# First-layer norm and transpose hand-off between the Scalar, Vector and Tensor engines, and the PSUM pair rotation of the pool mixer's matmul jobs

A Trainium2 kernel in raw Bass, reviewed for correctness before it was run.

## The reference

~~~python
import math
import jax, jax.numpy as jnp
from jax import lax
import numpy as np
D_MODEL = 1024
BATCH = 1
SEQ = 1024
DEPTH = 2
N_MIXERS = 3
EPS = 1e-6
NEG_BIG = -1e30
POOL_WINDOWS = (2, 4, 8, 16)
POOL_WIDTH = 2 * D_MODEL
POOL_GROUP = POOL_WIDTH // len(POOL_WINDOWS)
ATT_GROUPS = ((128, 1), (512, 4), (2048, 16))
ATT_HEAD_DIM = 128
ATT_HEADS = D_MODEL // ATT_HEAD_DIM
ATT_WIDTH = ATT_HEADS * ATT_HEAD_DIM
ROPE_DIM = ATT_HEAD_DIM // 4
ROPE_THETA = 500000.0
RET_HEADS = 4
RET_QK_DIM = D_MODEL // RET_HEADS
RET_V_DIM = 2 * D_MODEL // RET_HEADS
RET_QK = RET_HEADS * RET_QK_DIM
RET_V = RET_HEADS * RET_V_DIM
RET_CHUNK = 128
RET_THETA = 10000.0
RET_DECAY_BASE = 5.0
N_POOL_LAYERS = len(range(0, DEPTH, N_MIXERS))
N_ATT_LAYERS = len(range(1, DEPTH, N_MIXERS))
N_RET_LAYERS = len(range(2, DEPTH, N_MIXERS))
kernel_name = "hybrid_pool_dilattn_retention_encoder"
F32 = jnp.float32
def rms_norm(x, w):
    x32 = x.astype(F32)
    y = x32 * lax.rsqrt(jnp.mean(x32 * x32, axis=-1, keepdims=True) + EPS)
    return (y * w.astype(F32)).astype(x.dtype)
def rotary(x, pos, rot_dim, theta):
    half = rot_dim // 2
    inv_freq = 1.0 / (theta ** (jnp.arange(half, dtype=F32) * 2.0 / rot_dim))
    ang = pos.astype(F32)[:, None] * inv_freq[None, :]
    cos = jnp.cos(ang)[None, :, None, :]
    sin = jnp.sin(ang)[None, :, None, :]
    xr = x[..., :rot_dim].astype(F32)
    x1, x2 = xr[..., :half], xr[..., half:]
    rot = jnp.concatenate([x1 * cos - x2 * sin, x2 * cos + x1 * sin], axis=-1).astype(x.dtype)
    return jnp.concatenate([rot, x[..., rot_dim:]], axis=-1)
def centred_window_mean(u, window):
    B, S, C = u.shape
    cs = jnp.concatenate([jnp.zeros((B, 1, C), F32), jnp.cumsum(u.astype(F32), axis=1)], axis=1)
    t = jnp.arange(S)
    lo = jnp.clip(t - window // 2, 0, S)
    hi = jnp.clip(t - window // 2 + window, 0, S)
    count = (hi - lo).astype(F32)
    return (cs[:, hi] - cs[:, lo]) / count[None, :, None]
def pool_mixer(h, w_in, w_group, scale, w_out):
    B, S, _ = h.shape
    proj = h @ w_in
    u, gate = proj[..., :POOL_WIDTH], proj[..., POOL_WIDTH:]
    ug = u.reshape(B, S, len(POOL_WINDOWS), POOL_GROUP)
    pooled = jnp.stack([centred_window_mean(ug[:, :, g], w) for g, w in enumerate(POOL_WINDOWS)], axis=2)
    diff = (pooled - ug.astype(F32)).astype(h.dtype)
    mixed = jnp.einsum('bsgc,gcd->bsgd', diff, w_group).reshape(B, S, POOL_WIDTH) * scale
    return (mixed * jax.nn.silu(gate)) @ w_out
def dilated_window_attention(q, k, v, dilation, n_side):
    B, S, H, Dh = q.shape
    blk = n_side
    seg = dilation * blk
    Sp = -(-S // seg) * seg
    nblk = Sp // seg
    def to_sub(t):
        t = jnp.pad(t, ((0, 0), (0, Sp - S), (0, 0), (0, 0)))
        return t.reshape(B, nblk, blk, dilation, H, Dh).transpose(0, 3, 1, 2, 4, 5)
    def band(t):
        tp = jnp.pad(t, ((0, 0), (0, 0), (1, 1), (0, 0), (0, 0), (0, 0)))
        return jnp.concatenate([tp[:, :, :-2], tp[:, :, 1:-1], tp[:, :, 2:]], axis=3)
    qb = to_sub(q)
    kw, vw = band(to_sub(k)), band(to_sub(v))
    r = jnp.arange(dilation)[:, None, None]
    bidx = jnp.arange(nblk)[None, :, None]
    c = jnp.arange(3 * blk)
    key_sub = (bidx - 1) * blk + c[None, None, :]
    key_pos = key_sub * dilation + r
    key_ok = (key_sub >= 0) & (key_pos < S)
    offs = c[None, :] - blk - jnp.arange(blk)[:, None]
    band_ok = jnp.abs(offs) <= n_side
    mask = key_ok[:, :, None, :] & band_ok[None, None]
    scores = jnp.einsum('brnqhe,brnkhe->brnhqk', qb, kw).astype(F32) * (Dh ** -0.5)
    scores = jnp.where(mask[None, :, :, None], scores, NEG_BIG)
    m = jnp.max(scores, axis=-1, keepdims=True)
    p = jnp.exp(scores - m)
    den = jnp.sum(p, axis=-1, keepdims=True)
    o = jnp.einsum('brnhqk,brnkhe->brnhqe', p, vw.astype(F32)) / den
    lse = (m + jnp.log(den))[..., 0]
    o = o.transpose(0, 2, 4, 1, 3, 5).reshape(B, Sp, H, Dh)[:, :S]
    lse = lse.transpose(0, 2, 4, 1, 3).reshape(B, Sp, H)[:, :S]
    return o, lse
def dilated_attention_mixer(h, w_in, q_norm, k_norm, w_out):
    B, S, _ = h.shape
    n_g = len(ATT_GROUPS)
    proj = h @ w_in
    qkv = proj[..., :3 * n_g * ATT_WIDTH].reshape(B, S, n_g, 3, ATT_HEADS, ATT_HEAD_DIM)
    gate = proj[..., 3 * n_g * ATT_WIDTH:]
    pos = jnp.arange(S)
    outs, lses = [], []
    for g, (window, dil) in enumerate(ATT_GROUPS):
        q = rotary(rms_norm(qkv[:, :, g, 0], q_norm[g]), pos, ROPE_DIM, ROPE_THETA)
        k = rotary(rms_norm(qkv[:, :, g, 1], k_norm[g]), pos, ROPE_DIM, ROPE_THETA)
        o, lse = dilated_window_attention(q, k, qkv[:, :, g, 2], dil, window // (2 * dil))
        outs.append(o)
        lses.append(lse)
    weights = jax.nn.softmax(jnp.stack(lses, axis=0), axis=0)
    o = jnp.einsum('gbsh,gbshe->bshe', weights, jnp.stack(outs, axis=0))
    y = o.reshape(B, S, ATT_WIDTH).astype(h.dtype) * jax.nn.silu(gate)
    return y @ w_out
def retention_scan(q, k, v, log_gamma, include_diag):
    B, S, H, dk = q.shape
    dv = v.shape[-1]
    C = RET_CHUNK
    N = S // C
    def chunks(t):
        return t.astype(F32).reshape(B, N, C, H, t.shape[-1]).transpose(1, 0, 3, 2, 4)
    qc, kc, vc = chunks(q), chunks(k), chunks(v)
    i = jnp.arange(C, dtype=F32)
    diff = i[:, None] - i[None, :]
    keep = (diff >= 0) if include_diag else (diff > 0)
    inner_decay = jnp.where(keep[None], jnp.exp(jnp.where(keep, diff, 0.0)[None] * log_gamma[:, None, None]), 0.0)
    q_decay = jnp.exp((i + 1.0)[None, :] * log_gamma[:, None])[..., None]
    k_decay = jnp.exp((C - 1.0 - i)[None, :] * log_gamma[:, None])[..., None]
    chunk_decay = jnp.exp(C * log_gamma)[:, None, None]
    def step(state, inp):
        qi, ki, vi = inp
        inner = jnp.einsum('bhqd,bhkd->bhqk', qi, ki) * inner_decay
        out = jnp.einsum('bhqk,bhkv->bhqv', inner, vi) + jnp.einsum('bhqd,bhdv->bhqv', qi * q_decay, state)
        state = state * chunk_decay + jnp.einsum('bhkd,bhkv->bhdv', ki * k_decay, vi)
        return state, out
    _, out = lax.scan(step, jnp.zeros((B, H, dk, dv), F32), (qc, kc, vc))
    return out.transpose(1, 0, 3, 2, 4).reshape(B, S, H, dv)
def retention_mixer(h, w_in, decay_exp, w_out):
    B, S, _ = h.shape
    proj = h @ w_in
    qf, kf, qb, kb, v, gate = jnp.split(proj, [RET_QK, 2 * RET_QK, 3 * RET_QK, 4 * RET_QK, 4 * RET_QK + RET_V], axis=-1)
    pos = jnp.arange(S)
    scale = RET_QK_DIM ** -0.5
    def rot(t):
        return rotary(t.reshape(B, S, RET_HEADS, RET_QK_DIM), pos, RET_QK_DIM, RET_THETA)
    vh = v.reshape(B, S, RET_HEADS, RET_V_DIM)
    log_gamma = jnp.log1p(-jnp.exp2(-decay_exp.astype(F32)))
    fwd = retention_scan(rot(qf), rot(kf) * scale, vh, log_gamma[0], True)
    bwd = retention_scan(rot(qb)[:, ::-1], (rot(kb) * scale)[:, ::-1], vh[:, ::-1], log_gamma[1], False)[:, ::-1]
    y = fwd + bwd
    y = y * lax.rsqrt(jnp.mean(y * y, axis=-1, keepdims=True) + EPS)
    y = y.reshape(B, S, RET_V).astype(h.dtype) * jax.nn.silu(gate)
    return y @ w_out
def setup_inputs(seed: int = 0) -> dict:
    key = jax.random.key(seed)
    ks = jax.random.split(key, 20)
    n_g = len(ATT_GROUPS)
    def dense(k, shape, fan_in):
        return jax.random.normal(k, shape, F32) * (fan_in ** -0.5)
    def gain(k, shape):
        return 1.0 + 0.02 * jax.random.normal(k, shape, F32)
    x = jax.random.normal(ks[0], (BATCH, SEQ, D_MODEL), F32)
    pool_norm = gain(ks[1], (N_POOL_LAYERS, D_MODEL))
    pool_w_in = dense(ks[2], (N_POOL_LAYERS, D_MODEL, 2 * POOL_WIDTH), D_MODEL)
    pool_w_group = dense(ks[3], (N_POOL_LAYERS, len(POOL_WINDOWS), POOL_GROUP, POOL_GROUP), POOL_GROUP)
    pool_scale = gain(ks[4], (N_POOL_LAYERS, POOL_WIDTH))
    pool_w_out = dense(ks[5], (N_POOL_LAYERS, POOL_WIDTH, D_MODEL), POOL_WIDTH)
    att_norm = gain(ks[6], (N_ATT_LAYERS, D_MODEL))
    att_w_in = dense(ks[7], (N_ATT_LAYERS, D_MODEL, 3 * n_g * ATT_WIDTH + ATT_WIDTH), D_MODEL)
    att_q_norm = gain(ks[8], (N_ATT_LAYERS, n_g, ATT_HEAD_DIM))
    att_k_norm = gain(ks[9], (N_ATT_LAYERS, n_g, ATT_HEAD_DIM))
    att_w_out = dense(ks[10], (N_ATT_LAYERS, ATT_WIDTH, D_MODEL), ATT_WIDTH)
    ret_norm = gain(ks[11], (N_RET_LAYERS, D_MODEL))
    ret_w_in = dense(ks[12], (N_RET_LAYERS, D_MODEL, 4 * RET_QK + 2 * RET_V), D_MODEL)
    ret_decay = (RET_DECAY_BASE + jnp.arange(RET_HEADS, dtype=F32))[None, None, :] \
        + 0.1 * jax.random.normal(ks[13], (N_RET_LAYERS, 2, RET_HEADS), F32)
    ret_w_out = dense(ks[14], (N_RET_LAYERS, RET_V, D_MODEL), RET_V)
    return {"x": x,
            "pool_norm": pool_norm, "pool_w_in": pool_w_in, "pool_w_group": pool_w_group,
            "pool_scale": pool_scale, "pool_w_out": pool_w_out,
            "att_norm": att_norm, "att_w_in": att_w_in, "att_q_norm": att_q_norm,
            "att_k_norm": att_k_norm, "att_w_out": att_w_out,
            "ret_norm": ret_norm, "ret_w_in": ret_w_in, "ret_decay": ret_decay, "ret_w_out": ret_w_out}
def reference(x, pool_norm, pool_w_in, pool_w_group, pool_scale, pool_w_out,
              att_norm, att_w_in, att_q_norm, att_k_norm, att_w_out,
              ret_norm, ret_w_in, ret_decay, ret_w_out):
    for layer in range(DEPTH):
        kind, idx = layer % N_MIXERS, layer // N_MIXERS
        if kind == 0:
            h = rms_norm(x, pool_norm[idx])
            x = x + pool_mixer(h, pool_w_in[idx], pool_w_group[idx], pool_scale[idx], pool_w_out[idx])
        elif kind == 1:
            h = rms_norm(x, att_norm[idx])
            x = x + dilated_attention_mixer(h, att_w_in[idx], att_q_norm[idx], att_k_norm[idx], att_w_out[idx])
        else:
            h = rms_norm(x, ret_norm[idx])
            x = x + retention_mixer(h, ret_w_in[idx], ret_decay[idx], ret_w_out[idx])
    return x
_drawn_inputs = setup_inputs
def setup_inputs(seed=0):
    import zlib
    import numpy as np
    out = dict(_drawn_inputs(seed))
    spreads = {}
    factors = {'pool_norm': 3.948,
     'pool_scale': 6.204,
     'att_norm': 8.0,
     'att_q_norm': 8.0,
     'att_k_norm': 8.0}
    for name, (base, spread) in spreads.items():
        noise = np.random.default_rng([zlib.crc32(name.encode()), seed]).standard_normal(out[name].shape)
        drawn = base * np.exp(spread * noise) if base else spread * noise
        out[name] = __import__('jax').numpy.asarray(drawn.astype(out[name].dtype))
    for name, factor in factors.items():
        out[name] = (out[name] * factor).astype(out[name].dtype)
    return out
~~~

## The kernel before

This version failed with a data race:

~~~text
PsumBankConflict: PSUM bank conflict (core 0): Activation READ(pair3) and the earlier DVE READ(pair3) both use PSUM bank 6, partitions 0-31, and nothing orders them: the earlier instruction is DVE instruction #4 and engine Activation is only synchronized with DVE instructions through #2. Two engines may not access one 2048-byte PSUM bank within the same 32-partition quadrant at the same time, reads included and whether or not their bytes overlap (here partitions 0-127 on DVE and 0-127 on Activation): the bank is one single-ported RAM per partition and the hardware does not arbitrate. On trn2 the NEFF runs to completion and NRT reports TRAINIUM_NC_ERROR_TYPE_PSUM_COLLISION (NRT_EXEC_COMPLETED_WITH_ERR, code 1004), a colliding read can return corrupted data and a colliding Activation or DVE write is mostly dropped; measured for every pairing of a PE write, an Activation read or write and a DVE read or write in one block, clean across quadrants and across banks. Order the two with a semaphore wait, or put them on different banks. (neuron-cc's scheduler fences such pairs, in a pass concourse does not run; Tile serializes the accesses to each PSUM bank.)
Prior Instruction I-11475 : DVE TensorTensor wait:S[hhi_done]>=1 out=[dt.float32r@hTl_set+1088:[[9792, 128], [1088, 8], [1, 128]]] in=[dt.float32@pair3_set:[[1024, 128], [1, 1024]], dt.float32@hTh_set+1088:[[9792, 128], [1088, 8], [1, 128]]] op=AluOpType.subtract  update:S[hlo_done]++1
[cut]
~~~

Parts that the change does not touch are left out, as marked.

~~~python
from contextlib import ExitStack
import concourse.bass as bass
from concourse import mybir
F32 = mybir.dt.float32
F32R = mybir.dt.float32r
I32 = mybir.dt.int32
ALU = mybir.AluOpType
ACT = mybir.ActivationFunctionType
AX_X = mybir.AxisListType.X
P = 128
EPS = 1e-6
ROPE = 32
SIDE = 64
STRIDE = (1, 4, 8)
RES = STRIDE[-1]
WINDOWS = (2, 4, 8, 16)
PAD = 8
def encoder_program(nc, x, pool_norm, pool_w_in, pool_w_group, pool_scale, pool_w_out, att_norm, att_w_in,
                    att_q_norm, att_k_norm, att_w_out, ident_d, mask0_d, mask1_d, mask2_d, cos_d, sin_d,
                    edge_d, out):
    T, D = x.shape[1], x.shape[2]
    TB, KD = T // P, D // P
    PW = pool_w_out.shape[1]
    NG = len(WINDOWS)
    GB = PW // NG // P
    HD = P
    H = D // HD
    NA = 3
    HALF = 4
    SCALE = float(HD) ** -0.5
    TPAD = T + SIDE
    KW = T + 2 * SIDE
    NCHUNK = (H // HALF) * NA
    Q, K, V, G, Z = range(5)
    CHUNKS = ((0, 0), (1, 0), (0, 1), (0, 2), (1, 1), (1, 2))
    PARTS = []
# ... lines 37 to 44 left out
    x1_d = nc.dram_tensor("x1_spill", (T, D), F32, kind="Internal").ap()
    x2_d = nc.dram_tensor("x2_spill", (TB, P, D), F32, kind="Internal").ap()
    u0_d = nc.dram_tensor("u0_spill", (H // HALF, T, HALF * HD), F32, kind="Internal").ap()
    u1_d = nc.dram_tensor("u1_spill", (H // HALF, TB, P, HALF * HD), F32, kind="Internal").ap()
    d_d = nc.dram_tensor("diff_spill", (PW // P, P, T), F32, kind="Internal").ap()
    g_d = nc.dram_tensor("gate_spill", (PW // P, P, T), F32, kind="Internal").ap()
    st_d = nc.dram_tensor("stat_spill", (H // HALF, T, 2 * HALF), F32, kind="Internal").ap()
# ... lines 52 to 54 left out
    unit_of = {}
    def add(key, src, k, n):
        unit_of[key] = len(units)
        units.append((src, k, n))
    PLAIN = [("U", 0, c) for c in range(GB)]
    u_couples = [("U", g, h) for g in range(1, NG) for h in range(GB // 2)]
    g_couples = [("G", g, h) for g in range(NG) for h in range(GB // 2)]
    COUPLES = [k for both in zip(g_couples, u_couples) for k in both] + g_couples[len(u_couples):]
    NCOUPLE, NPROD = len(COUPLES), 7
# ... lines 64 to 67 left out
    NPLAIN = len(units)
# ... lines 69 to 71 left out
    LATER = len(units)
# ... lines 73 to 93 left out
    NU = len(units)
# ... lines 95 to 106 left out
    with ctx:
        def sb(name, shape, dt, stack=ctx):
            return stack.enter_context(nc.sbuf_tensor(name, shape, dt))
        sems = {}
        def sem(name):
            if name not in sems:
                sems[name] = ctx.enter_context(nc.semaphore(name))
# ... lines 114 to 117 left out
        with ExitStack() as spare:
            spare.enter_context(nc.sbuf_tensor("rows_h", [P, KD + 1, TPAD], F32))
# ... lines 120 to 122 left out
        with ExitStack() as spare:
            spare.enter_context(nc.sbuf_tensor("row0", [P, TPAD], F32))
            diff1 = sb("diff1", [P, 2, GB, T], F32R, spare)
            spare.enter_context(nc.sbuf_tensor("row1", [P, 1600], F32))
# ... lines 127 to 139 left out
        with ExitStack() as l0:
# ... lines 141 to 151 left out
            l0.enter_context(nc.sbuf_tensor("gap2", [P, 64], F32))
            with ExitStack() as spare:
                ttwo = sb("ttwo", [P, KD, T], F32R, spare)
            xs = sb("xs", [P, TB, D], F32, l0)
            bufU = sb("bufU", [P, T + 2 * PAD], F32, l0)
# ... lines 157 to 197 left out
        pair = [ctx.enter_context(nc.psum_tensor(f"pair{i}", [P, 1024], F32)) for i in range(4)]
# ... lines 199 to 204 left out
        def wview(u, lo):
            src, k, n = units[u]
            return ring(u)[:, 1 if lo else 0, :].rearrange("p (k c) -> p k c", k=k)
        def product_view(n, i, lo):
# ... lines 209 to 218 left out
        sq_done, xn_done = sem("sq_done"), sem("xn_done")
        xt_half, hhi_half, hlo_half = sem("xt_half"), sem("hhi_half"), sem("hlo_half")
        xt_done, hhi_done, hlo_done, hpad_done = sem("xt_done"), sem("hhi_done"), sem("hlo_done"), sem("hpad_done")
        u_done, g_done, m_done, o_done = sem("u_done"), sem("g_done"), sem("m_done"), sem("o_done")
        u_copied, d_ready, dhi_done, diff_done = sem("u_copied"), sem("d_ready"), sem("dhi_done"), sem("diff_done")
        whole_set, t_sum, t_hi, t_lo = sem("whole_set"), sem("t_sum"), sem("t_hi"), sem("t_lo")
        s_sum, prod_done, kept, c_added, c21_done = (sem("s_sum"), sem("prod_done"), sem("kept"), sem("c_added"),
                                                     sem("c21_done"))
# ... lines 227 to 236 left out
            sem("s_done"), sem("masked"), sem("p_done"), sem("ptr_done"), sem("pt_ready"), sem("pv_done"),
            sem("u_evac"))
        u_out = [sem(f"u_out{i}") for i in range(4)]
        st_out, st0_in, uin = sem("st_out"), sem("st0_in"), [sem("uin0"), sem("uin1")]
        hi_moved, lo_moved = sem("hi_moved"), sem("lo_moved")
        f_sub, f_exp, f_ready, merged = sem("f_sub"), sem("f_exp"), sem("f_ready"), sem("merged")
        th_done, gate_ready, y_ready = sem("th_done"), sem("gate_ready"), sem("y_ready")
        yt_done, yhi_done, ylo_done = sem("yt_done"), sem("yhi_done"), sem("ylo_done")
        out_ready = sem("out_ready")
        x1_in = [sem(f"x1_in{i}") for i in range(4)]
        out_sent = [sem(f"out_sent{i}") for i in range(4)]
        dve_step, table_loaded = sem("dve_step"), sem("table_loaded")
        jobs = [("M", 0, 0)]
        for g in range(NG):
            jobs += [("M", g, 1), ("M", g, 2)] + [("O", g, 0, tb) for tb in range(TB)] + [("M", g, 3)]
            if g < NG - 1:
                jobs.append(("M", g + 1, 0))
            jobs += [("O", g, 1, tb) for tb in range(TB)]
        pair_of = {j: (n + 2) % 4 for n, j in enumerate(jobs)}
        for n, j in enumerate(jobs[-TB:]):
            pair_of[j] = n % 3
        users = [None] * 4
        before = {}
        for j in jobs:
            before[j] = users[pair_of[j]]
            users[pair_of[j]] = j
        before["x"] = users[3]
        for n, j in enumerate(PLAIN):
            pair_of[j] = n % 4
        def couple_banks(n):
            return [bank(i + (4 if n % 2 else 0)) for i in range(3)]
        def released(job):
            kind, g = job[0], job[1]
            if kind == "M":
                return z_ready, GB * g + job[2] + 1
            return o_added, 2 * TB * g + TB * job[2] + job[3] + 1
        STAGED = [("S", 0), ("S", 1), ("S", 2)]
# ... lines 274 to 318 left out
        FIRST = (0, 1, 3, 4, 5, 6, 7)
        LEAD = 5
# ... lines 321 to 329 left out
        NT = len(PARTS) * TB
        NQK = NCHUNK * 2 * TB
# ... lines 332 to 358 left out
        SPILLED = {half: TB * (half + 3) for half in range(H // HALF)}
        FOLD = step_of(1, Q, TB - 1)
# ... lines 361 to 374 left out
        POOL_UNITS = [*range(UNITS0, UNITS0 + 4)]
        def x_pair(layer, tb):
            return pair[2 if (layer, tb) == (0, 1) else 3]
        def lo_ready(u):
# ... lines 379 to 417 left out
        def _(sp):
# ... lines 419 to 465 left out
            def load_stage(key):
                k = STAGED.index(key)
                if k < 8:
                    sp.wait_ge(prod_done, NPROD * NCOUPLE)
                    sp.wait_ge(c_added, 3 * NCOUPLE)
                elif STAGED[k - 8][0] == "S":
                    sp.wait_ge(z_done, STAGED[k - 8][1] + 1)
# ... lines 473 to 478 left out
            def load_x(tb):
                sp.wait_ge(prod_done, NPROD * NCOUPLE)
                sp.dma_start(xs[:, tb, :], x2[P * tb:P * tb + P, :]).then_inc(xin[tb], 16)
            def load_later(j):
# ... lines 483 to 509 left out
            sp.dma_start(bufG[:, :], pool_norm[0:1, :].to_broadcast([P, D])).then_inc(nw_in, 16)
            for u, (src, k, n) in enumerate(units):
                if u == 1:
                    sp.wait_ge(xin[1], 16)
                if u >= RAW:
                    sp.wait_ge(*raw_released(u - RAW))
                sp.dma_start(raw[:, u % RAW, :].rearrange("p (k c) -> p k c", k=k), src).then_inc(raw_in[u % RAW], 16)
                key = key_of[u]
                if u == 3:
# ... lines 519 to 553 left out
        def _(pool):
# ... lines 555 to 558 left out
            def split_lo(u):
                pool.wait_ge(w_hi, item(u) + 1)
                nc.gpsimd.tensor_tensor(lo_view(u), raw[:, u % RAW, :], hi_view(u).bitcast(F32),
                                        ALU.subtract).then_inc(w_lo_pool, 1)
            def inverse_roots(layer, *tbs):
                for tb in tbs:
                    n = layer * TB + tb
                    c = slice(tb, tb + 1)
                    pool.wait_ge(sq_done, n + 1)
                    if layer:
                        pool.wait_ge(xn_done, TB)
                    nc.gpsimd.tensor_scalar(var[:, c], ss[:, c], 1.0 / D, EPS, ALU.mult, ALU.add).then_inc(var_done, 1)
                    pool.wait_ge(var_done, n + 1)
                    nc.gpsimd.tensor_tensor(rstd[:, c], var[:, c], neg_half[:, 0:1], ALU.pow).then_inc(rstd_done, 1)
            def norm_x(layer):
                if layer == 0:
                    inverse_roots(layer, *range(TB))
                    return
                inverse_roots(layer, 0, 1, 2)
                for i in range(4):
                    split_lo(UNITS0 + i)
                    inverse_roots(layer, 3 + i)
                inverse_roots(layer, 7)
            def weight_sums(n):
                for i in range(2):
# ... lines 584 to 599 left out
            norm_x(0)
            for n in range(NCOUPLE):
                weight_sums(n)
            norm_x(1)
            order_masks()
            for n in range(NQK):
                pool.wait_ge(qss_done, n + 1)
                nc.gpsimd.tensor_scalar(qvar[:, :], qss[:, :], 1.0 / HD, EPS, ALU.mult, ALU.add).then_inc(qvar_done, 1)
                pool.wait_ge(qvar_done, n + 1)
                if n:
                    pool.wait_ge(qn_done, n)
                nc.gpsimd.tensor_tensor(qrstd[:, :], qvar[:, :], neg_half[:, :], ALU.pow).then_inc(qrstd_done, 1)
        @block.tensor
        def _(pe):
            def three(out, lh, ll, rh, rl, first, last, onto=False):
                nc.tensor.matmul(out, lh, rh, start=first, stop=False, skip_group_check=onto)
                nc.tensor.matmul(out, lh, rl, start=False, stop=False, skip_group_check=onto)
                return nc.tensor.matmul(out, ll, rh, start=False, stop=last, skip_group_check=onto)
            def transpose_x(layer, tb):
                n = layer * TB + tb
                pe.wait_ge(xn_done, n + 1)
                if tb and n > 1:
                    pe.wait_ge(hlo_done, n)
                    if layer == 0:
                        pe.wait_ge(whole_set, n)
                elif layer:
                    pe.wait_ge(*released(before["x"]))
                buf = (bufU, bufS)[tb % 2]
                for kd in range(KD):
                    last = nc.tensor.transpose(x_pair(layer, tb)[:, kd * P:kd * P + P], buf[:, kd * P:kd * P + P],
                                               ident[:, :])
                    if n == 1 and kd == KD // 2 - 1:
                        last.then_inc(xt_half, 1)
                last.then_inc(xt_done, 1)
            def features_by_tokens(u, pr, kdn, rh, rl, col=0):
                wh, wl = wview(u, False), wview(u, True)
                for kd in range(kdn):
                    for hf in range(2):
                        last = three(pair[pr][:, 512 * hf:512 * hf + 512], wh[:, kd, col:col + P],
                                     wl[:, kd, col:col + P], rh(kd, hf), rl(kd, hf), kd == 0, kd == kdn - 1)
                return last
            def tok(t):
                return lambda kd, hf: t[:, kd, 512 * hf:512 * hf + 512]
            pe.wait_ge(ident_in, 16)
            transpose_x(0, 0)
            transpose_x(0, 1)
            for q in range(4):
                quarter = slice(256 * q, 256 * q + 256)
                for c in range(3):
                    if c == 0 and q == 0:
                        pe.wait_ge(hlo_done, 1)
                        pe.wait_ge(hlo_half, 1)
                    elif c == 0:
                        pe.wait_ge(hlo_done, 2 * q + 2)
                    if q == 0:
                        pe.wait_ge(*lo_ready(c))
                        if c == 2:
                            pe.wait_ge(whole_set, 2)
                    wh, wl = wview(unit_of[("U", 0, c)], False), wview(unit_of[("U", 0, c)], True)
                    for kd in range(KD):
                        if c == 0 and q == 0 and kd == KD // 2:
                            pe.wait_ge(hlo_done, 2)
                        last = three(pair[c][:, quarter], wh[:, kd, :], wl[:, kd, :], rowsh[:, kd, quarter],
                                     rowsl[:, kd, quarter], kd == 0, kd == KD - 1)
                    if q == 3:
                        last.then_inc(u_done, 1)
                    elif c < 2:
                        transpose_x(0, 2 * q + 2 + c)
            for job in PLAIN[3:]:
                pe.wait_ge(whole_set, TB)
                u = unit_of[job]
                pe.wait_ge(*lo_ready(u))
                features_by_tokens(u, pair_of[job], KD, tok(rowsh), tok(rowsl)).then_inc(u_done, 1)
            HB = KD // 2
            left, right = slice(0, T // 2), slice(T // 2, T)
            def couple(n):
                X, Y, W = couple_banks(n)
                moving = [(X, lambda kd: (rowsh[:, kd, left], rowsl[:, kd, left])),
                          (W, lambda kd: (rowsh[:, HB + kd, left], rowsl[:, HB + kd, left])),
                          (X, lambda kd: (tone[:, HB + kd, right], tone[:, HB + kd, left])),
                          (Y, lambda kd: (tone[:, kd, left], tone[:, kd, right])),
                          (X, lambda kd: (ttwo[:, kd, left], ttwo[:, kd, right])),
                          (Y, lambda kd: (rowsh[:, HB + kd, right], rowsl[:, HB + kd, right])),
                          (X, lambda kd: (ttwo[:, HB + kd, left], ttwo[:, HB + kd, right]))]
                for i, (out, rhs) in enumerate(moving):
                    if i == 0:
                        if n >= 2:
                            pe.wait_ge(c21_done, n - 1)
# ... lines 688 to 715 left out
                    last.then_inc(prod_done, 1)
            for n in range(NCOUPLE):
                couple(n)
            def output_part(g, po, tb, i):
                u, pr = unit_of[("O", g, po, i)], pair_of[("O", g, po, tb)]
                for hf in range(2):
                    features = slice(512 * hf, 512 * hf + 512)
                    last = three(pair[pr][:, features], zh[:, i, P * tb:P * tb + P], zl[:, i, P * tb:P * tb + P],
                                 wview(u, False)[:, 0, features], wview(u, True)[:, 0, features], i == 0, i == 1)
                return last
            X_AFTER = (3, 4, 5, 7)
            for n, job in enumerate(jobs):
                if before[job]:
                    pe.wait_ge(*released(before[job]))
                elif n == 0:
                    pe.wait_ge(c21_done, NCOUPLE - 1)
                    pe.wait_ge(c_added, 3 * (NCOUPLE - 1))
                elif n == 2:
                    pe.wait_ge(c21_done, NCOUPLE)
                    pe.wait_ge(c_added, 3 * NCOUPLE)
                kind, g = job[0], job[1]
                pr = pair_of[job]
                if kind == "M":
                    c = job[2]
# ... lines 740 to 864 left out
            def values(n):
# ... lines 866 to 871 left out
                vb = value_blocks(group(c), b)
                for i, v in enumerate(vb):
                    last = nc.tensor.matmul(bank(7)[:, P * h:P * h + P], pt[:, n % 2, P * i:P * i + P],
                                            vv[:, v, HD * h:HD * h + HD], start=(i == 0), stop=(i == len(vb) - 1))
                last.then_inc(pv_done, 1)
            pe.wait_ge(o_added, 2 * TB * NG)
            for t in range(TB // 2):
                pe.wait_ge(hlo_done, TB + t + 1)
                for i in range(4):
                    project(t, i)
                transpose_x(1, TB // 2 + t)
            for t in range(TB // 2, NT):
                for i, (to_score, to_transpose, to_value) in enumerate(pairs(t)):
                    if t <= TB // 2 + 1 and i == 0:
                        pe.wait_ge(hlo_done, TB + t + 1 if t == TB // 2 else 2 * TB)
                    if tile_at(t)[1] == Z:
                        project_out(t, i)
# ... lines 889 to 903 left out
        def _(dve):
            steps = [0]
            def link(ins):
                steps[0] += 1
                ins.then_inc(dve_step, 1)
                dve.wait_ge(dve_step, steps[0])
            def split_lo(u):
                dve.wait_ge(w_hi, item(u) + 1)
# ... lines 912 to 917 left out
            def add_out(g, po, tbs=range(TB)):
                for tb in tbs:
                    n = 2 * TB * g + TB * po + tb
                    if n < TB:
                        dve.wait_ge(xin[tb], 16 * 2)
                    dve.wait_ge(o_done, n + 1)
                    nc.vector.tensor_tensor(xs[:, tb, :], pair[pair_of[("O", g, po, tb)]][:, :], xs[:, tb, :],
                                            ALU.add).then_inc(o_added, 1)
            def norm_x(layer):
                def lows(tb):
                    n = layer * TB + tb
                    if n == 1:
                        for part, (high, low) in enumerate(((hhi_half, hlo_half), (hhi_done, hlo_done))):
                            kds = slice(KD // 2 * part, KD // 2 * (part + 1))
                            dve.wait_ge(high, 1 if part == 0 else 2)
                            nc.vector.tensor_tensor(rowsl[:, kds, P:2 * P],
                                                    x_pair(0, 1)[:, 512 * part:512 * part + 512].rearrange(
                                                        "p (k c) -> p k c", c=P),
                                                    rowsh[:, kds, P:2 * P].bitcast(F32), ALU.subtract).then_inc(low, 1)
                        return
                    dve.wait_ge(hhi_done, n + 1)
                    nc.vector.tensor_tensor(rowsl[:, :, P * tb:P * tb + P],
                                            x_pair(layer, tb)[:, :].rearrange("p (k c) -> p k c", k=KD),
                                            rowsh[:, :, P * tb:P * tb + P].bitcast(F32), ALU.subtract).then_inc(hlo_done, 1)
                def scale(tb):
                    dve.wait_ge(rstd_done, layer * TB + tb + 1)
                    if tb >= 2:
                        dve.wait_ge(xt_done, layer * TB + tb - 1)
                    nc.vector.scalar_tensor_tensor(out=(bufU, bufS)[tb % 2][:, 0:D], in0=xs[:, tb, :],
                                                   scalar=rstd[:, tb:tb + 1], in1=bufG[:, :], op0=ALU.mult,
                                                   op1=ALU.mult).then_inc(xn_done, 1)
                def add(tb):
                    add_out(NG - 1, 1, (tb,))
                if layer == 0:
                    dve.wait_ge(nw_in, 16)
                    scale(0)
                    scale(1)
                    split_lo(0)
                    lows(0)
                    lows(1)
                    split_lo(1)
                    for tb in range(2, TB, 2):
                        scale(tb)
                        scale(tb + 1)
                        lows(tb)
                        if tb < 6:
                            split_lo(tb // 2 + 1)
                        lows(tb + 1)
                    return
                add(0)
                add(1)
                add(2)
                dve.wait_ge(nw_in, 16 * 2)
                scale(0)
                scale(1)
                add(3)
                lows(0)
                scale(2)
                add(4)
                lows(1)
                scale(3)
                add(5)
                lows(2)
                scale(4)
                add(6)
                add(7)
                scale(5)
                lows(3)
                lows(4)
                scale(6)
                lows(5)
                scale(7)
                lows(6)
                lows(7)
                dve.wait_ge(hlo_done, TB + 1)
                nc.vector.tensor_copy(rowsl[:, :, T:TPAD], rowsl[:, :, 0:SIDE].bitcast(F32)).then_inc(hpad_done, 1)
            norm_x(0)
            def turned_sums():
                upper, lower = slice(0, KD // 2), slice(KD // 2, KD)
                left, right = slice(0, T // 2), slice(T // 2, T)
                b11, b12, b21, b22 = (whole[:, upper, left], whole[:, upper, right], whole[:, lower, left],
                                      whole[:, lower, right])
                dve.wait_ge(whole_set, TB)
                nc.vector.tensor_tensor(b22, b22, b12, ALU.subtract).then_inc(t_sum, 1)
                nc.vector.tensor_tensor(b12, b12, b11, ALU.subtract).then_inc(t_sum, 1)
                dve.wait_ge(t_sum, 2)
                nc.vector.tensor_tensor(b11, b22, b11, ALU.add).then_inc(t_sum, 1)
                dve.wait_ge(t_sum, 3)
                nc.vector.tensor_tensor(b21, b21, b11, ALU.subtract).then_inc(t_sum, 1)
            def turned_low(i):
                src, high, low = turned(i)
                dve.wait_ge(t_hi, i + 1)
                if i == 2:
                    dve.wait_ge(t_lo, 2)
                nc.vector.tensor_tensor(low, src, high.bitcast(F32), ALU.subtract).then_inc(t_lo, 1)
            def window(g, c, part=None):
                w, q = WINDOWS[g], c % 2
                if part != 1 and GB * g + c:
                    dve.wait_ge(d_ready, GB * g + c)
                u = ubuf[:, q, :]
                src, spare_, k, n = u, [bufU, bufS], 1, 0
                while k < w:
                    ext = w // 2 - k
# ... lines 1021 to 1024 left out
                    if part is None or part == n // 2:
                        link(nc.vector.tensor_tensor(dst[:, lo:lo + num], src[:, lo + a:lo + a + num],
                                                     src[:, lo + b:lo + b + num], ALU.add))
                    src, spare_, k, n = dst, spare_[::-1], 2 * k, n + 1
                if part == 0:
                    return
                ends = src[:, PAD:PAD + T].rearrange("p (a b) -> p a b", b=8)[:, 0:TB * 16:TB * 16 - 1, :]
                link(nc.vector.tensor_tensor(ends, ends, edge[:, g, :, :], ALU.mult))
                nc.vector.scalar_tensor_tensor(out=u[:, PAD:PAD + T], in0=src[:, PAD:PAD + T], scalar=1.0 / w,
                                               in1=u[:, PAD:PAD + T], op0=ALU.mult, op1=ALU.subtract).then_inc(d_ready, 1)
            def plain_window(c):
                dve.wait_ge(u_copied, c + 1)
                window(0, c)
            def add_quarter(n, i):
                X, Y, W = couple_banks(n)
                src, h, p, q, right = ((W, 0, 2, 0, 0), (X, 2, 5, 1, 1), (Y, 1, 6, 0, 1))[i]
                kind, g, hh = COUPLES[n]
                dve.wait_ge(prod_done, NPROD * n + p)
# ... lines 1043 to 1045 left out
                dst = ubuf[:, q, PAD:PAD + T] if kind == "U" else gbuf[q][:, :]
                nc.vector.tensor_tensor(dst[:, 512 * right:512 * right + 512], src, held[h], ALU.add).then_inc(c_added, 1)
            def first_window(n):
                kind, g, hh = COUPLES[n]
# ... lines 1050 to 1057 left out
            def diff_low(g, c):
                n = GB * g + c
                src = diff0_stage(c) if g == 0 else staged(("D", g, c))[0]
                d = diffs[g % 2]
                dve.wait_ge(dhi_done, n + 1)
                nc.vector.tensor_tensor(d[:, 1, c, :], src, d[:, 0, c, :].bitcast(F32),
                                        ALU.subtract).then_inc(diff_done, 1)
            def z_first(n):
                buf, there = staged(("S", n))
                dve.wait_ge(*there)
                dve.wait_ge(m_done, n + 1)
                nc.vector.scalar_tensor_tensor(out=buf, in0=pair[pair_of[("M", n // GB, n % GB)]][:, :],
                                               scalar=pscale[:, n:n + 1], in1=buf, op0=ALU.mult,
                                               op1=ALU.mult).then_inc(z_ready, 1)
# ... lines 1072 to 1075 left out
            nc.vector.memset(ubuf[:, :, 0:PAD], 0.0)
            link(nc.vector.memset(ubuf[:, :, PAD + T:], 0.0))
            turned_sums()
            turned_low(0)
# ... lines 1080 to 1098 left out
            plain_window(3)
            for n in range(1, NCOUPLE):
                add_quarter(n, 0)
                if n < NCOUPLE - 1:
                    for i in range(5):
                        split_product(n + 1, i)
# ... lines 1105 to 1252 left out
            def add_rows(t):
# ... lines 1254 to 1257 left out
                if t == NT - 1:
                    for hf in range(2):
                        features = slice(512 * hf, 512 * hf + 512)
                        dve.wait_ge(proj_done, t + 1 + hf)
                        nc.vector.tensor_tensor(xb[:, m % 4, features], pair[3 - b % 2][:, features],
# ... lines 1263 to 1266 left out
            for t in range(NT + 1):
# ... lines 1268 to 1277 left out
                if part == G:
                    take_gate(t - 1)
                for i, (to_score, to_transpose, _) in enumerate(pairs(t)):
                    if i % 2 == 0 and i // 2 < len(stages):
                        stages[i // 2](t - 1)
                    if i == 1 and FOLD <= t < FOLD + KD:
                        move_low(t - FOLD)
                    if i == 1 and t == LEAD:
# ... lines 1286 to 1301 left out
        def _(act):
            for tb in range(2):
                act.dma_start(xs[:, tb, :], x2[P * tb:P * tb + P, :]).then_inc(xin[tb], 16)
            def split_hi(u):
# ... lines 1306 to 1312 left out
                elif u >= LATER:
                    act.wait_ge(prod_done, NPROD * (NCOUPLE - 1) + (1, 3, 5, 7)[u - LATER])
                nc.scalar.activation(hi_view(u), raw[:, u % RAW, :], ACT.Copy).then_inc(w_hi, 1)
            def split_product(n, i):
# ... lines 1317 to 1326 left out
            def norm_x(layer):
                def highs(tb):
                    n = layer * TB + tb
                    if n == 1:
                        for part, (turned, high) in enumerate(((xt_half, hhi_half), (xt_done, hhi_done))):
                            kds = slice(KD // 2 * part, KD // 2 * (part + 1))
                            act.wait_ge(turned, 1 if part == 0 else 2)
                            nc.scalar.activation(rowsh[:, kds, P:2 * P],
                                                 x_pair(0, 1)[:, 512 * part:512 * part + 512].rearrange(
                                                     "p (k c) -> p k c", c=P), ACT.Copy).then_inc(high, 1)
                        return
                    act.wait_ge(xt_done, n + 1)
                    nc.scalar.activation(rowsh[:, :, P * tb:P * tb + P],
                                         x_pair(layer, tb)[:, :].rearrange("p (k c) -> p k c", k=KD),
                                         ACT.Copy).then_inc(hhi_done, 1)
                def keep_whole(tb):
                    act.wait_ge(xt_done, tb + 1)
                    nc.scalar.activation(whole[:, :, P * tb:P * tb + P],
                                         x_pair(0, tb)[:, :].rearrange("p (k c) -> p k c", k=KD),
                                         ACT.Copy).then_inc(whole_set, 1)
                def square(tb):
                    n = layer * TB + tb
                    if layer == 0:
                        act.wait_ge(xin[tb], 16)
                    else:
                        act.wait_ge(o_added, 2 * TB * NG - TB + tb + 1)
                        act.dma_start(x1_d[P * tb:P * tb + P, :], xs[:, tb, :]).then_inc(x1_out, 16)
                    if n:
                        act.wait_ge(sq_done, n)
                    nc.scalar.activation(squares[:, :], xs[:, tb, :], ACT.Square,
                                         accum_out=ss[:, tb:tb + 1]).then_inc(sq_done, 1)
                    if layer == 0 and tb and tb + 2 < TB:
                        for ahead in (1, 2) if tb == 1 else (2,):
                            act.dma_start(xs[:, tb + ahead, :],
                                          x2[P * (tb + ahead):P * (tb + ahead + 1), :]).then_inc(xin[tb + ahead], 16)
                square(0)
                square(1)
                if layer == 0:
                    split_hi(0)
                    highs(0)
                    highs(1)
                    split_hi(1)
                    keep_whole(0)
                    keep_whole(1)
                    for tb in range(2, TB, 2):
                        square(tb)
                        square(tb + 1)
                        highs(tb)
                        keep_whole(tb)
                        if tb < 6:
                            split_hi(tb // 2 + 1)
                        highs(tb + 1)
                        keep_whole(tb + 1)
                    return
                square(2)
                for i in range(3):
                    split_hi(UNITS0 + i)
                    highs(i)
                    square(3 + i)
                split_hi(UNITS0 + 3)
                square(6)
                highs(3)
# ... lines 1389 to 1391 left out
                act.wait_ge(hhi_done, TB + 1)
                nc.scalar.activation(rowsh[:, :, T:TPAD], rowsh[:, :, 0:SIDE].bitcast(F32),
                                     ACT.Copy).then_inc(hpad_done, 1)
            act.wait_ge(zero_set, 1)
# ... lines 1396 to 1398 left out
            def copy_u(c):
                act.wait_ge(u_done, c + 1)
                if c >= 2:
                    act.wait_ge(d_out[c % 2], 16)
                nc.scalar.activation(ubuf[:, c % 2, PAD:PAD + T], pair[pair_of[("U", 0, c)]][:, :],
                                     ACT.Copy).then_inc(u_copied, 1)
            def store_gate(n):
                act.dma_start(g_d[n], gbuf[n % 2][:, :]).then_inc(g_out[n % 2], 16)
            def turned_high(i):
                src, high, low = turned(i)
                act.wait_ge(t_sum, (1, 4, 3, 2)[i])
                if i >= 2:
                    act.wait_ge(t_lo, (1, 3)[i - 2])
                nc.scalar.activation(high, src, ACT.Copy).then_inc(t_hi, 1)
            def keep(n, i):
                X, Y, W = couple_banks(n)
# ... lines 1415 to 1423 left out
            def last_quarter(n):
                X, Y, W = couple_banks(n)
# ... lines 1426 to 1440 left out
            def diff_high(g, c):
                d = diffs[g % 2]
                if g == 0:
                    act.wait_ge(d0_in, 16 * GB)
                    act.wait_ge(prod_done, NPROD * (NCOUPLE - 1) + 4)
                    src = diff0_stage(c)
                else:
                    src, there = staged(("D", g, c))
                    act.wait_ge(*there)
                    if g >= 2:
                        act.wait_ge(m_done, GB * (g - 1))
                nc.scalar.activation(d[:, 0, c, :], src, ACT.Copy).then_inc(dhi_done, 1)
            def z_high(n):
                act.wait_ge(z_ready, n + 1)
# ... lines 1455 to 1478 left out
            last_quarter(0)
            for n in range(1, NCOUPLE):
                more = n < NCOUPLE - 1
                keep(n, 0)
# ... lines 1483 to 1609 left out
            def load_rows(m):
# ... lines 1611 to 1615 left out
                src = x2_d[b] if m >= TB else x1_d.rearrange("(j r) c -> r j c", r=RES)[b]
                act.dma_start(xb[:, m % 4, :], src).then_inc(x1_in[m % 4], 16)
            def store_rows(m):
                b = m % TB
# ... lines 1620 to 1674 left out
_INS = ["x", "pool_norm", "pool_w_in", "pool_w_group", "pool_scale", "pool_w_out", "att_norm", "att_w_in",
# ... lines 1676 to 1701 left out
def kernel(**inputs):
# ... lines 1703 to 1709 left out
    for name, a in given.items():
        arrays[f"in_{name}_dram"] = a
        args.append(nc.dram_tensor(f"in_{name}_dram", a.shape, mybir.dt.from_np(a.dtype), kind="ExternalInput").ap())
    shape = inputs["x"].shape
    args.append(nc.dram_tensor("out_dram", shape, F32, kind="ExternalOutput").ap())
# ... lines 1715 to 1718 left out
~~~

## The change

The change removes the Scalar and Vector engines' concurrent reads of one PSUM pair while the first layer's normalised rows are split into high and low parts. For token blocks 2 to 7 the Scalar engine copies the transposed block into `whole`, and the Vector engine takes the low part from that copy. For blocks 0 and 1 `whole` is rebuilt in SBUF as high plus low. The first pair of the mixer's job rotation now follows the parity of `NCOUPLE`, so that the first jobs land on the banks that the second-to-last couple has released.

~~~diff
--- before.py
+++ after.py
@@ -251,9 +251,9 @@
             jobs += [("M", g, 1), ("M", g, 2)] + [("O", g, 0, tb) for tb in range(TB)] + [("M", g, 3)]
             if g < NG - 1:
                 jobs.append(("M", g + 1, 0))
             jobs += [("O", g, 1, tb) for tb in range(TB)]
-        pair_of = {j: (n + 2) % 4 for n, j in enumerate(jobs)}
+        pair_of = {j: (n + 2 * (NCOUPLE % 2)) % 4 for n, j in enumerate(jobs)}
         for n, j in enumerate(jobs[-TB:]):
             pair_of[j] = n % 3
         users = [None] * 4
         before = {}
@@ -617,12 +617,12 @@
                 return nc.tensor.matmul(out, ll, rh, start=False, stop=last, skip_group_check=onto)
             def transpose_x(layer, tb):
                 n = layer * TB + tb
                 pe.wait_ge(xn_done, n + 1)
-                if tb and n > 1:
+                if layer == 0 and n > 2:
+                    pe.wait_ge(whole_set, n - 2)
+                elif tb and n > 1:
                     pe.wait_ge(hlo_done, n)
-                    if layer == 0:
-                        pe.wait_ge(whole_set, n)
                 elif layer:
                     pe.wait_ge(*released(before["x"]))
                 buf = (bufU, bufS)[tb % 2]
                 for kd in range(KD):
@@ -652,10 +652,8 @@
                     elif c == 0:
                         pe.wait_ge(hlo_done, 2 * q + 2)
                     if q == 0:
                         pe.wait_ge(*lo_ready(c))
-                        if c == 2:
-                            pe.wait_ge(whole_set, 2)
                     wh, wl = wview(unit_of[("U", 0, c)], False), wview(unit_of[("U", 0, c)], True)
                     for kd in range(KD):
                         if c == 0 and q == 0 and kd == KD // 2:
                             pe.wait_ge(hlo_done, 2)
@@ -665,9 +663,9 @@
                         last.then_inc(u_done, 1)
                     elif c < 2:
                         transpose_x(0, 2 * q + 2 + c)
             for job in PLAIN[3:]:
-                pe.wait_ge(whole_set, TB)
+                pe.wait_ge(whole_set, TB - 2)
                 u = unit_of[job]
                 pe.wait_ge(*lo_ready(u))
                 features_by_tokens(u, pair_of[job], KD, tok(rowsh), tok(rowsl)).then_inc(u_done, 1)
             HB = KD // 2
@@ -935,10 +933,13 @@
                                                         "p (k c) -> p k c", c=P),
                                                     rowsh[:, kds, P:2 * P].bitcast(F32), ALU.subtract).then_inc(low, 1)
                         return
                     dve.wait_ge(hhi_done, n + 1)
-                    nc.vector.tensor_tensor(rowsl[:, :, P * tb:P * tb + P],
-                                            x_pair(layer, tb)[:, :].rearrange("p (k c) -> p k c", k=KD),
+                    src = x_pair(layer, tb)[:, :].rearrange("p (k c) -> p k c", k=KD)
+                    if layer == 0 and tb >= 2:
+                        dve.wait_ge(whole_set, tb - 1)
+                        src = whole[:, :, P * tb:P * tb + P]
+                    nc.vector.tensor_tensor(rowsl[:, :, P * tb:P * tb + P], src,
                                             rowsh[:, :, P * tb:P * tb + P].bitcast(F32), ALU.subtract).then_inc(hlo_done, 1)
                 def scale(tb):
                     dve.wait_ge(rstd_done, layer * TB + tb + 1)
                     if tb >= 2:
@@ -962,8 +963,14 @@
                         lows(tb)
                         if tb < 6:
                             split_lo(tb // 2 + 1)
                         lows(tb + 1)
+                        if tb == 2:
+                            first = slice(0, 2 * P)
+                            dve.wait_ge(hlo_done, 2)
+                            dve.wait_ge(hlo_half, 1)
+                            link(nc.vector.tensor_tensor(whole[:, :, first], rowsh[:, :, first].bitcast(F32),
+                                                         rowsl[:, :, first].bitcast(F32), ALU.add))
                     return
                 add(0)
                 add(1)
                 add(2)
@@ -996,9 +1003,10 @@
                 upper, lower = slice(0, KD // 2), slice(KD // 2, KD)
                 left, right = slice(0, T // 2), slice(T // 2, T)
                 b11, b12, b21, b22 = (whole[:, upper, left], whole[:, upper, right], whole[:, lower, left],
                                       whole[:, lower, right])
-                dve.wait_ge(whole_set, TB)
+                dve.wait_ge(whole_set, TB - 2)
+                dve.wait_ge(dve_step, steps[0])
                 nc.vector.tensor_tensor(b22, b22, b12, ALU.subtract).then_inc(t_sum, 1)
                 nc.vector.tensor_tensor(b12, b12, b11, ALU.subtract).then_inc(t_sum, 1)
                 dve.wait_ge(t_sum, 2)
                 nc.vector.tensor_tensor(b11, b22, b11, ALU.add).then_inc(t_sum, 1)
@@ -1365,10 +1373,8 @@
                     split_hi(0)
                     highs(0)
                     highs(1)
                     split_hi(1)
-                    keep_whole(0)
-                    keep_whole(1)
                     for tb in range(2, TB, 2):
                         square(tb)
                         square(tb + 1)
                         highs(tb)
~~~

## The check

The check is the build for the chip, then a run in the instruction-level simulator with its race detector on. The run must end, and the outputs must be finite and agree with the reference within bounds. The ways it can end:

A. it passes
B. a data race: two accesses to the same memory (SBUF, PSUM or DRAM) that nothing orders, a PSUM bank conflict among them
C. a semaphore race: a wait that different increments can meet, or an increment or clear that is not ordered with a wait and can change what the wait sees
D. deadlock or hang: instructions wait on each other for ever, whether the build finds the cycle, the simulator stops, or the run times out
E. NaN or inf turns up in an output or on the way
F. wrong values: finite, but they differ from the reference by more than the check allows
G. a read of memory that was never written or still holds another tile's data, or an access out of bounds
H. the build refuses the kernel: no space, an operand or instruction that the hardware rules do not allow, or a check of the builder such as low-precision accumulation
I. the chip stops the program with an error

## The review, before the run

**PSUM pair 3 (banks 6 and 7), layer 0.** Blocks 0 and 2 to 7 are transposed here.
- Block 0: ACT `highs(0)` raises `hhi_done` to 1, and DVE `lows(0)` reads after that. ACT no longer runs `keep_whole(0)`, which was the reported read pair.
- ACT's next read of the pair is `highs(2)`, behind `xt_done >= 3`. PE issues transpose 2 only after `hlo_done >= 2`, so the chain DVE, PE, ACT is closed.
- Blocks 2 to 7: both PSUM readers, `highs` and `keep_whole`, are on ACT. DVE takes `src = whole[:, :, P * tb:P * tb + P]`.
- PE overwrites the pair for block n after `whole_set >= n - 2`. `keep_whole` now starts at block 2, so `keep_whole(n-1)` is increment n-2. Transposes 3 to 7 wait for 1 to 5, which is exact.
- `PLAIN[3]` on pair 3 waits for `TB - 2` = 6, the last increment.

**PSUM pair 2 (banks 4 and 5).** Block 1 is split by bank. DVE part 0 on bank 4 may overlap ACT part 1 on bank 5, which is allowed. The removed `whole_set` wait before c == 2 is covered. In program order PE has already met `hlo_half >= 1` and `hlo_done >= 2`, so both DVE reads of pair 2 are over, and ACT's reads precede them.

**`whole`.**
- Columns 256 to 1023 come from ACT. `lows(tb)` waits `whole_set >= tb - 1`, which matches the count.
- Columns 0 to 255 come from the new DVE add. It waits `hlo_done >= 2` and `hlo_half >= 1`, which cover all three writes of those `rowsl` columns. The `rowsh` halves were awaited by the earlier `lows`.
- The add goes through `link`, so `turned_sums` reads it after completion, and it waits `whole_set >= 6` for the rest.
- `turned_sums` overwrites bytes that `lows` read earlier on the same engine; the linked `memset` just before it comes after every `lows` and has been waited for. The existing code relies on the engine's order between its first two subtractions, where `b12` is overwritten right after it is read.
- All 1024 columns are written. The shapes agree at [128, 8, 256].

**Deadlock.** Transpose 3 needs `keep_whole(2)`, which needs transpose 2, issued after q = 0, c = 0. `lows(3)` needs `keep_whole(3)`, which needs transpose 3, issued after c = 1. Quarter 1 waits `hlo_done >= 4`, and nothing before it on DVE needs quarter 1. The later quarters repeat the pattern. No visible wait on `whole_set` still asks for 8.

**Pair rotation.** `NCOUPLE` is 8 gate couples plus 6 u couples, 14, so the offset is 0.
- Couple 13 is odd and uses banks 4 to 6; couple 12 uses banks 0 to 2.
- Jobs 0 and 1 wait for `c21_done >= 13` and `c_added >= 39`, then take pairs 0 and 1, which couple 12 has released. Jobs 2 and 3 follow `c21_done >= 14` and `c_added >= 42` on pairs 2 and 3. The old offset put job 0 on couple 13's banks.
- There are 80 jobs. The last eight use pairs 0 to 2. The last earlier user of pair 3 is job 71, `("M", 3, 3)`, so `before["x"]` waits `z_ready >= 16`. The jobs of the last output part already need that z, so no cycle appears.
- Jobs 72 to 74 follow jobs 68 to 70 on the same pairs through `o_added` 54 to 56, all earlier DVE adds.

**Numerics.** For blocks 2 to 7 the low part sees the same fp32 bits as before, since `whole` is used unrounded as fp32. For blocks 0 and 1, high plus low can differ from x only by the rounding of the low part, which is negligible.

**Semaphores.** `whole_set` is raised by ACT alone, `hlo_done` and `dve_step` by DVE alone. `link` counts through `steps[0]`, so one extra step shifts nothing visible.

**Hardware rules.** The Trainium skill's PSUM page says a read against a read on one bank and quadrant collides across engines. No such pair remains in the visible layer-0 code. Layer 1 keeps ACT, DVE, PE order through `hhi_done` and `hlo_done`.

**Least trusted.** The earlier version stopped within its first few DVE instructions, so everything after the norm is unproven by that run. The parity repair shows that the couple count was an unsettled assumption. The omitted waits at the start of `couple(0)` and `couple(1)`, and the SBUF overlays of `whole`, cannot be checked from the text.

A 0.69, B 0.13, C 0.02, D 0.06, E 0.01, F 0.05, G 0.02, H 0.02, I 0.00

Forecast: A

## The result

The version passed the check.

## Why

**What the earlier run decides.** The tool stopped the earlier version at an Activation read of `pair3` that nothing orders after an earlier DVE subtraction on that pair. The subtraction waits on `hhi_done` at 1 and raises `hlo_done`, so it is `lows(0)`. The only Activation read of `pair3` that nothing ordered against it was `keep_whole(0)`, which waited on `xt_done` alone. `highs(0)` comes before `lows(0)`, and `highs(2)` comes after it through PE. This version passed the same check, so that pair is closed.

**Pair 3, blocks 2 to 7.** `highs` and `keep_whole` read the pair, both on the Scalar engine. The Vector engine reads SBUF instead: `src = whole[:, :, P * tb:P * tb + P]`, behind `dve.wait_ge(whole_set, tb - 1)`. Counting now starts at block 2, so `keep_whole(tb)` is increment tb - 1, and block 7 is the sixth and last. A bound one lower would let the Vector engine read columns that nothing orders after their write.

**Reuse of pair 3 by PE.** Transpose n overwrites what `keep_whole(n-1)` read, and that is increment n - 2, so `pe.wait_ge(whole_set, n - 2)` is exact from n = 3 on. Transpose 2 still waits for `hlo_done` at 2, past `lows(0)`. `PLAIN[3]` waits for `TB - 2`, which is 6.

**Counts.** With the first two `keep_whole` calls gone, `whole_set` ends at 6. Of the visible waits on it, three moved: the one in `transpose_x`, the one in the `PLAIN[3:]` loop, and the one in `turned_sums`; the one before c == 2 was dropped. A wait left at `TB` would ask for 8 and never end. The old bound n in `transpose_x` would stop PE at transpose 2 already, asking for 2 before any `keep_whole` could have run. The dropped wait before c == 2 was not needed, since PE had met `hlo_half` at 1 and `hlo_done` at 2 earlier in program order.

**Columns 0 to 255 of `whole`.** No Scalar copy writes them now. One Vector add of `rowsh` and `rowsl` does, behind `hlo_done` at 2 and `hlo_half` at 1, which cover the three writes of `rowsl` for blocks 0 and 1. It goes through `link`, which already waits for completion, so the added `dve.wait_ge(dve_step, steps[0])` only repeats that. Without the add, `turned_sums` would have read columns that no visible line writes for this use. The comparison with the reference passed with the rebuilt sum.

**Order across engines.** Transpose 3 comes in PE's code after the first quarter's c == 1 work and waits for `keep_whole(2)`. That needs transpose 2, issued after c == 0. `lows(3)` then needs transpose 3. Quarter 1 asks for `hlo_done` at 4, and the Vector engine needs nothing of quarter 1 to get there.

**Job rotation.** `NCOUPLE` is 8 + 6 = 14. The last couple, 13, is odd and uses banks 4 to 6. Job 0's visible waits cover only couples 0 to 12 (`c21_done` at 13, `c_added` at 39), so by them it must stay off pairs 2 and 3. `(n + 2 * (NCOUPLE % 2)) % 4` gives it pair 0, and jobs 2 and 3 wait for couple 13 first. The old offset of 2 put job 0 on banks 4 and 5 before couple 13 was known to be drained. The earlier run stopped before that place, so a failure there was not run.

**Not settled.** Only the whole change ran; no run has the hand-off fix without the rotation fix. The SBUF placement of `whole` and the bodies of `keep`, `last_quarter` and the start of `couple` are left out, so for those only the pass speaks.

## On a chip

The simulator pass does not show that the chip keeps an in-order Vector write behind an earlier Vector read of the same bytes. `turned_sums` relies on this where it overwrites `b12` right after reading it. For unsynchronised data hazards between two instructions, the Trainium skill's VectorE page reports measurements only of the opposite one, a read after a write, so nothing shown settles this case.

## The review in hindsight

The forecast was right. Two steps decided it: listing every reader of pair 3 by engine after the change, and counting `whole_set` afresh from block 2, so that each bound (n - 2, tb - 1, `TB - 2`) could be matched to one `keep_whole`. The check that "No visible wait on `whole_set` still asks for 8" closed the likeliest hang.

The review also worked out `NCOUPLE` as 14 and saw that the old rotation put job 0 on couple 13's banks, a place the earlier run never reached. That showed by counting what the second half of the change guards against, though no run has failed there.

There is one small gap. It says that the add "goes through `link`, so `turned_sums` reads it after completion", but does not note that the new wait on `dve_step` is therefore redundant. This does not affect the result. The doubts it kept, the start of `couple` and the overlays of `whole`, concern lines that are left out, and the pass answers them only as a whole.

## What to carry to other kernels

When two engines read one PSUM bank, look for an order between the reads as well as between writes and reads; the Trainium skill's PSUM page says that reads against reads collide too. Moving one reader to an SBUF copy behind the other engine's semaphore removes that pair of reads; the order of the copy's own bytes and of the bank's next write then has to be checked. After removing a producer's first calls, recount its semaphore and check every wait on it, since a stale total can hang and a bound that is too low can race. When a run stops early, check the later bank assignments by counting, because that run says nothing about them.
